# A change to a kernel

A Trainium2 kernel in raw Bass. Each change is traced through the code before it is run; then its result is given, and at the end why.

## The inputs

From the reference program:

~~~python
D_MODEL = 1024
BATCH = 1
SEQ = 1024
DEPTH = 1
HGRN_HEADS = 4
HGRN_DK = 128
HGRN_DV = 128
HGRN_WIDTH = HGRN_HEADS * HGRN_DK
CHUNK = 64
ATTN_HEADS = 8
ATTN_KV_HEADS = 2
ATTN_GROUP = ATTN_HEADS // ATTN_KV_HEADS
ATTN_HD = 64
ATTN_WIDTH = ATTN_HEADS * ATTN_HD
KV_WIDTH = ATTN_KV_HEADS * ATTN_HD
WINDOW = 128
BLOCK = 128
MIX_WIDTH = HGRN_HEADS * HGRN_DV + ATTN_WIDTH
PROJ_WIDTH = 4 * HGRN_WIDTH + ATTN_WIDTH + 2 * KV_WIDTH
SPLITS = [HGRN_WIDTH, 2 * HGRN_WIDTH, 3 * HGRN_WIDTH, 4 * HGRN_WIDTH,
          4 * HGRN_WIDTH + ATTN_WIDTH, 4 * HGRN_WIDTH + ATTN_WIDTH + KV_WIDTH]
D_FF = -(-8 * D_MODEL // (3 * 256)) * 256
EPS = 1e-6
NEG_INF = -1e30
kernel_name = "hymba_hgrn2_swa_sink_block"
_drawn_inputs = setup_inputs
def setup_inputs(seed: int = 0) -> dict:
    key = jax.random.key(seed)
    ks = jax.random.split(key, 14)
    f32 = jnp.float32
    nrm = lambda k, shape, scale: jax.random.normal(k, shape, f32) * scale
    return {
        "x": jax.random.normal(ks[0], (BATCH, SEQ, D_MODEL), f32),
        "norm1_gain": 1.0 + nrm(ks[1], (DEPTH, D_MODEL), 0.02),
        "w_in": nrm(ks[2], (DEPTH, D_MODEL, PROJ_WIDTH), D_MODEL ** -0.5),
        "hgrn_lb_logits": nrm(ks[3], (DEPTH + 1, HGRN_WIDTH), 0.5),
        "hgrn_out_gain": 1.0 + nrm(ks[4], (DEPTH, HGRN_DV), 0.02),
        "q_norm_gain": 1.0 + nrm(ks[5], (DEPTH, ATTN_HD), 0.02),
        "k_norm_gain": 1.0 + nrm(ks[6], (DEPTH, ATTN_HD), 0.02),
        "attn_sinks": nrm(ks[7], (DEPTH, ATTN_HEADS), 0.5),
        "w_out": nrm(ks[8], (DEPTH, MIX_WIDTH, D_MODEL), MIX_WIDTH ** -0.5),
        "norm2_gain": 1.0 + nrm(ks[9], (DEPTH, D_MODEL), 0.02),
        "w_ffn_gate": nrm(ks[10], (DEPTH, D_MODEL, D_FF), D_MODEL ** -0.5),
        "w_ffn_up": nrm(ks[11], (DEPTH, D_MODEL, D_FF), D_MODEL ** -0.5),
        "w_ffn_down": nrm(ks[12], (DEPTH, D_FF, D_MODEL), D_FF ** -0.5),
    }
def setup_inputs(seed=0):
    import zlib
    import numpy as np
    out = dict(_drawn_inputs(seed))
    spreads = {}
    factors = {'norm1_gain': 4.031,
     'hgrn_out_gain': 6.507,
     'q_norm_gain': 8.0,
     'k_norm_gain': 8.0,
     'attn_sinks': 64.0,
     'norm2_gain': 12.306}
    for name, (base, spread) in spreads.items():
        noise = np.random.default_rng([zlib.crc32(name.encode()), seed]).standard_normal(out[name].shape)
        drawn = base * np.exp(spread * noise) if base else spread * noise
        out[name] = __import__('jax').numpy.asarray(drawn.astype(out[name].dtype))
    for name, factor in factors.items():
        out[name] = (out[name] * factor).astype(out[name].dtype)
    return out
~~~

## The kernel

This version passes the check below. Parts that the changes do not touch are left out, as marked.

~~~python
from contextlib import ExitStack
import concourse.bass as bass
from concourse import mybir
ALU = mybir.AluOpType
ACT = mybir.ActivationFunctionType
AX = mybir.AxisListType
F32 = mybir.dt.float32
F32R = mybir.dt.float32r
BF16 = mybir.dt.bfloat16
I8 = mybir.dt.int8
P = 128
D = 1024
T = 1024
KT = D // P
HALF = 512
NH = 4
NC = T // P
HD = 64
AH, KVH = 8, 2
GRP = AH // KVH
VW = (NH * P + KVH * HD) // 2
# ... lines 22 to 26 left out
LEVELS = 6
# ... lines 28 to 32 left out
N_PROJ = 5 + 3 * NH
# ... lines 34 to 51 left out
def schedule():
    def proj(tiles):
        return [("P", 2 * u + half, part) for u in tiles for half in range(2) for part in range(4)]
# ... lines 55 to 66 left out
    def mix(dense, steps, lead=0):
# ... lines 68 to 88 left out
    order = [("W", 0), ("WL", 0), ("W", 1), ("WL", 1)]
# ... lines 90 to 106 left out
    steps = [visits[-1], [("HK", 0)], [("HQ", 0)], [("HS", 0), ("H2", 0)], [("HM", 0)], [("HD", 0)],
             [("LV", 0, 0), ("EB", 0)], [("LX", 0, 0), ("KT", 0)], [("KE", 0), ("LV", 0, 1), ("LV", 0, 2)]]
    order += mix(take(8 + H0_EXTRA), steps)
    for h in range(NH):
        last = h == NH - 1
        steps = []
# ... lines 113 to 116 left out
        steps[0] = [("LX", h, 1), ("LV", h, 3)] + steps[0] + [("HI", h)]
# ... lines 118 to 122 left out
        if last:
            steps[5] += [("MS", 6), ("ML", 6)]
            order += mix(take(n_p + 32 - taken[0]), steps)
        else:
            if h == NH - 2:
                for step in mix(take(n_p - taken[0]), steps[:LEVELS - 1]):
                    order += [step]
                    if step[:2] == ("P", 2 * N_PROJ - 1):
                        order += [("MS", step[2])] + ([("ML", step[2] - 1)] if step[2] else [])
                order += [("ML", 3)] + mix(take(TAIL), steps[LEVELS - 1:])
            else:
# ... lines 134 to 140 stand in the diff
            steps[4] += [("HM", h + 1)]
# ... lines 142 to 148 stand in the diff
                steps[7] += [("ML", 5)]
                order += mix(take(OUT_EARLY - TAIL), steps)
            else:
                order += mix(take(8 + OC_EXTRA), steps, lead=1)
    order += [step for _, step in due if step[0] == "W"] + [("XW", 0)]
    def oc(*c):
        return [("OC", NH - 1, i) for i in c]
    def o(*g):
        res = []
        for i in g:
            res += [("O", i, part) for part in range((2, 2, 1)[i // 16])] + [("E", i)]
        return res
# ... lines 161 to 169 stand in the diff
    order += part(27, 1) + [("NT", 0), ("NT", 1), ("OL", 0)] + part(28, 0) + [("NT", 2), ("OL", 1)] + part(28, 1)
    order += part(29, 0) + [("NT", 3), ("OL", 2)] + part(29, 1) + [("OL", 3)] + o(30) + [("NT", 4)] + o(31) + [("NA", 1)]
    order += [("NT", 5), ("OL", 4), ("NT", 6), ("OL", 5), ("NT", 7), ("OL", 6), ("OL", 7), ("C", "gate")]
    order += [("FG", 0, k) for k in range(4)] + [("SS", 1)] + [("FG", 0, k) for k in range(4, KT)]
    res = []
    for step in order:
# ... lines 176 to 179 left out
def build(nc, xT, wv, wproj, wo_a, wo_b, wo_c, wg, wu, wd, gain1, gain2, lbl, ogain, qgain, kgain, sinks, yT):
    ctx = ExitStack()
    with ctx:
        used = {}
        def at(name, kb, shape, dt=F32):
            return nc.alloc_sbuf_tensor_at(name, shape, dt, offset=16640 + int(kb * KB))
        def sem(name):
            return ctx.enter_context(nc.semaphore(name))
        ones = at("ones", 0, [P, P])
# ... lines 189 to 191 left out
        band = at("band", 1.5, [P, P])
        bandq = at("bandq", 2, [P, P], I8)
# ... lines 194 to 199 stand in the diff
        g1, g2 = small[:, 0:8], small[:, 8:16]
        lb_in = small[:, 16:24]
# ... lines 202 to 214 left out
        mhi0 = at("mhi0", 39, [P, 4, T], F32R)
        mlo0 = at("mlo0", 55, [P, 4, T], F32R)
# ... lines 217 to 222 stand in the diff
        att = at("att", 91, [P, 4, T])
        rec = at("rec", 107, [P, NH, T])
# ... lines 225 to 229 left out
        vraw = at("vraw", 147, [P, KT * VW])
        vhi = [at(f"vhi{i}", 157 + 10 * i, [P, KT * VW], F32R) for i in range(2)]
        vlo = [at(f"vlo{i}", 177 + 10 * i, [P, KT * VW], F32R) for i in range(2)]
# ... lines 233 to 240 left out
        pT = [at(f"pT{i}", kb, [P, 2, GRP * P]) for i, kb in enumerate((179.125, 175.125))]
# ... lines 242 to 246 left out
        M = [at("M0", 167, [P, T]), at("M1", 171, [P, T])]
        A = at("A", 175, [P, T])
        X0 = at("X0", 179, [P, T])
        KDT = at("KDT", 183, [P, NC, P])
# ... lines 251 to 256 stand in the diff
            return (X0, X0, rawf, M[0])[hh]
        wbhi = [at(f"wbhi{i}", kb, [P, 6 * P], F32R) for i, kb in enumerate((147, 159))]
        wblo = [at(f"wblo{i}", kb, [P, 6 * P], F32R) for i, kb in enumerate((195, 163))]
# ... lines 260 to 302 left out
        arlo = [[at(f"arlo{b}{i}", kb, [P, 4, 2 * P], F32R) for i, kb in enumerate(kbs)]
# ... lines 304 to 308 left out
        arhi = [[at(f"arhi{b}{i}", kb, [P, 4, 2 * P], F32R) for i, kb in enumerate(kbs)]
# ... lines 310 to 312 left out
        PIECE = ((0, 2), (2, 4), (4, 6), (6, 7))
# ... lines 314 to 317 left out
        ublo = [[at(f"ublo{r}{i}", kb, [P, PIECE[i][1] - PIECE[i][0], HALF], F32R) for i, kb in enumerate(kbs)]
                for r, kbs in enumerate(lo_kb)]
        ubhi = [[at(f"ubhi{r}{i}", kb, [P, PIECE[i][1] - PIECE[i][0], HALF], F32R) for i, kb in enumerate(kbs)]
                for r, kbs in enumerate(hi_kb)]
        yacc = [at(f"yacc{q}", kb, [P, 4, HALF]) for q, kb in enumerate((143, 127, 163, 47))]
# ... lines 323 to 325 left out
        ps = ctx.enter_context(nc.psum_tensor("ps", [P, 8, HALF], F32))
# ... lines 327 to 334 left out
        s_lb = sem("lb_step")
        s_lbact = sem("lb_exp_or_near_spread")
# ... lines 337 to 343 stand in the diff
        s_blk, s_ash, s_asl = sem("blk_ready"), sem("an_sq_hi"), sem("an_sq_lo")
        s_asq, s_ass, s_aln, s_ars, s_an = sem("an_sq"), sem("an_sum"), sem("an_ln"), sem("an_rstd"), sem("an_done")
# ... lines 346 to 351 left out
        s_sig, s_kq, s_lnf, s_scan, s_gm = sem("sigmoids"), sem("k_and_q"), sem("log_f"), sem("decay_sums"), sem("swish_g")
        s_eb, s_qi, s_e2, s_kd = sem("exp_b"), sem("qi"), sem("exp_tail"), sem("kd")
        s_kt, s_kte = sem("kd_t"), sem("kd_t_evac")
# ... lines 355 to 361 stand in the diff
        s_hst = [sem(f"h{x}_stored") for x in range(2)]
        s_nsq, s_nacc, s_nss, s_nln, s_nrs = (sem("n2_square"), sem("n2_added"), sem("n2_sum"), sem("n2_ln"),
# ... lines 364 to 386 left out
        s_ubhi, s_ublo = sem("hid_hi"), sem("hid_lo")
        s_dprod, s_dseedb, s_dseedc = sem("down_product"), sem("down_p1_in_b"), sem("down_p1p6_in_c")
        s_dadd, s_fold = sem("down_added"), sem("p5_folded")
        s_out = sem("y_out")
        order = schedule()
# ... lines 392 to 408 left out
        STAGES = FT // 2 + 1
        N = 2 * STAGES
# ... lines 411 to 415 left out
        def banks(g):
            return ((3, 4, 5, 6), (0, 1, 2, 7))[g % 2]
        def up_buffer(g):
            return (1, g // 2) if g % 2 == 0 else (0, (g + 1) // 2)
        def stage_pairs(s):
            return [j for j in (s - 1, s) if 0 <= j < STAGES - 1]
        def a_base(s):
            return 4 * s - 2 if s else 0
# ... lines 424 to 434 stand in the diff
        @block.sync
        def _(sp):
# ... lines 437 to 441 left out
            for k in range(2, KT):
                sp.dma_start(vraw[:, k * VW:(k + 1) * VW], wv[0, :, k * VW:(k + 1) * VW]).then_inc(s_vraw[k], 16)
# ... lines 444 to 539 left out
            for s in range(2, STAGES):
                n = 2 * s - 3
                unit = 3 <= s < STAGES - 1
                if unit:
                    if s == STAGES - 2:
                        sp.wait_ge(s_hidout, 16 * (GROUPS // 2))
                    sp.wait_ge(s_dprod, ddone[5, n])
                    unit_in(s, 0)
                sp.wait_ge(s_dprod, ddone[2, n])
                weights_in(s, 0, 3)
                if unit:
                    unit_in(s, 1)
                    sp.wait_ge(s_dprod, ddone[7, n])
                    unit_in(s, 2)
                sp.wait_ge(s_dprod, ddone[4, n])
# ... lines 555 to 557 left out
            yv = yT.rearrange("(k p) t -> k p t", p=P)
            for n in range(N - 4, N):
                q, m = n % 4, 4 * (n % 4 // 2) + n % 2
                if n < N - 1:
                    sp.wait_ge(s_dadd, dadded["C12", n])
                    sp.dma_start(yv[m, :, :].rearrange("p (x t) -> p x t", x=2), yacc[q][:, 0:2, :]).then_inc(s_out, 16)
                    sp.wait_ge(s_dadd, dadded["C21", n])
# ... lines 565 to 575 stand in the diff
                b, n_in = up_buffer(g)
                gw, uw, sw = graw[g % 2], uraw[b], s12[g % 2]
                pool.wait_ge(s_uraw[b], 16 * n_in)
                pool.wait_ge(s_graw[g % 2], 16 * ((g + 1) // 2))
                if g == 1:
                    pool.wait_ge(s_on, NH - 1 + 2)
                elif g == 2:
                    pool.wait_ge(s_lmm, 2 * LEVELS * NH)
# ... lines 584 to 586 left out
                nc.gpsimd.tensor_tensor(sw[:, 0:HALF], uw[:, 0:HALF], uw[:, HALF:D], ALU.add).then_inc(s_sum, 1)
                pool.wait_ge(s_sum, n + 1)
                nc.gpsimd.tensor_tensor(sw[:, HALF:D], sw[:, 0:HALF], gw[:, 0:HALF], ALU.subtract).then_inc(s_sum, 1)
                if g > 1:
                    pool.wait_ge(s_34lo, g - 1)
                nc.gpsimd.tensor_tensor(s34[:, 0:HALF], gw[:, 0:HALF], uw[:, 0:HALF], ALU.subtract).then_inc(s_sum, 1)
                pool.wait_ge(s_sum, n + 2)
                nc.gpsimd.tensor_tensor(s34[:, HALF:D], gw[:, HALF:D], sw[:, HALF:D], ALU.subtract).then_inc(s_sum, 1)
# ... lines 595 to 710 left out
            def down_sums(s):
# ... lines 712 to 737 left out
                for i in range(len(prs)):
                    r, m = araw[b][i], asum[b][i]
                    nc.gpsimd.tensor_tensor(m[:, 2, :], r[:, 2, :], m[:, 1, :], ALU.subtract).then_inc(s_asum, 1)
            def fold_p5(q):
                n = N - 8 + q
                pool.wait_ge(s_dadd, dadded["C22", n])
                nc.gpsimd.tensor_tensor(yacc[q][:, 1, :], yacc[q][:, 1, :], p5acc[q][:, :], ALU.add).then_inc(s_fold, 1)
                nc.gpsimd.tensor_tensor(yacc[q][:, 3, :], yacc[q][:, 3, :], p5acc[q][:, :], ALU.add).then_inc(s_fold, 1)
# ... lines 746 to 763 left out
        def _(act):
            nc.scalar.dma_start(g1, gain1).then_inc(s_g1, 16)
# ... lines 766 to 771 stand in the diff
                nc.scalar.activation(sq[:, 1 + k % 3 if k else 0, :], x[:, k, :], ACT.Square).then_inc(s_sq, 1)
            for k in range(KT):
                if k == 0:
                    act.wait_ge(s_g1, 32)
                    nc.scalar.activation(uhi[:, k, 0:HALF], x[:, k, 0:HALF], ACT.Copy, scale=g1[:, k:k + 1])\
                        .then_inc(s_uhi, 1)
                act.wait_ge(s_vraw[k], 16)
                nc.scalar.activation(vhi[0][:, k * VW:(k + 1) * VW], vraw[:, k * VW:(k + 1) * VW], ACT.Copy)\
                    .then_inc(s_vhi, 1)
                if k < 2:
                    if k:
                        act.wait_ge(s_x1a, 16)
                        nc.scalar.activation(uhi[:, k, 0:HALF], x[:, k, 0:HALF], ACT.Copy, scale=g1[:, k:k + 1])\
                            .then_inc(s_uhi, 1)
                    act.wait_ge(s_x[k], 16)
                    nc.scalar.activation(uhi[:, k, HALF:T], x[:, k, HALF:T], ACT.Copy, scale=g1[:, k:k + 1])\
                        .then_inc(s_uhi, 1)
                else:
                    act.wait_ge(s_x[k], 16)
                    nc.scalar.activation(uhi[:, k, :], x[:, k, :], ACT.Copy, scale=g1[:, k:k + 1]).then_inc(s_uhi, 1)
# ... lines 792 to 794 left out
            for i in range(KT):
                act.wait_ge(s_vraw[i], 32)
# ... lines 797 to 802 stand in the diff
            nc.scalar.activation(rtok, rtok, ACT.Exp, scale=-0.5).then_inc(s_rtok, 1)
            act.wait_ge(s_rtok, 2)
            def value_out(g):
                n, t = g // NC, g % NC
                act.wait_ge(s_vmm, g + 1)
                nc.scalar.activation(v[:, t, n * VW:(n + 1) * VW], ps[:, g % 8, 0:VW], ACT.Copy,
                                     scale=rtok[:, t:t + 1]).then_inc(s_vev, 1)
            def gate_hi(g):
                act.wait_ge(s_graw[g % 2], 16 * ((g + 1) // 2))
                nc.scalar.activation(ghi[g % 2][:, :], graw[g % 2][:, :], ACT.Copy).then_inc(s_ghi, 1)
            def s12_hi(g):
                act.wait_ge(s_sum, 4 * g - 2)
                nc.scalar.activation(s12hi[g % 2][:, :], s12[g % 2][:, :], ACT.Copy).then_inc(s_12hi, 1)
            def s34_hi(g):
# ... lines 817 to 819 left out
                nc.scalar.activation(s34hi[:, :], s34[:, :], ACT.Copy).then_inc(s_34hi, 1)
            def a22_hi(g):
# ... lines 822 to 825 left out
                nc.scalar.activation(ahi[:, :], uraw[b][:, HALF:D], ACT.Copy).then_inc(s_22hi, 1)
# ... lines 827 to 835 left out
            for step in order:
# ... lines 837 to 939 left out
                elif kind == "LV":
                    _, hh, lv = step
                    L = 2 << lv
                    act.wait_ge(s_lvs, LEVELS * hh + lv + 1)
                    if lv == 0:
# ... lines 945 to 947 left out
                        nc.scalar.activation(M[1][:, :], M[1][:, :], ACT.Exp, scale=-1.0).then_inc(s_lve, 1)
# ... lines 949 to 952 left out
                elif kind == "LM" and step[2] >= SHORT:
                    _, hh, lv = step
# ... lines 955 to 961 left out
                    act.wait_ge(s_lmm, 2 * (LEVELS * hh + lv + 1))
# ... lines 963 to 967 left out
                    else:
                        far = ps[0:HD, 3 + lv % 2, :].rearrange("p (c t) -> p c t", t=HD)
                        nc.scalar.activation(A3[0:HD, :, HD:P], far, ACT.Copy).then_inc(s_sprd, 1)
                elif kind == "OC":
                    _, hh, c = step
                    if c % 4 == 3:
                        x2 = c // 4
                        act.wait_ge(s_oc, NC * hh + c + 1)
# ... lines 976 to 986 stand in the diff
                    nc.scalar.activation(on_tmp(hh)[:, :], ps[:, 5:7, :], ACT.Ln, scale=1.0 / P, bias=eps)\
                        .then_inc(s_oln, 1)
                    act.wait_ge(s_oln, hh + 1)
                    nc.scalar.activation(on_tmp(hh)[:, :], on_tmp(hh)[:, :], ACT.Exp, scale=-0.5).then_inc(s_ors, 1)
                elif kind == "MS":
                    i = step[1]
                    if i < 4:
                        act.wait_ge(*((s_ufree, i + 1) if i < 3 else (s_pmm, 2 * N_PROJ)))
                        dst, src = mhi0[:, i, :], att[:, i, :]
                    else:
                        act.wait_ge(s_on, i - 3)
# ... lines 998 to 1009 stand in the diff
                    act.wait_ge(s_oss, 2 * NH - 2 + x2 + 1)
                    nc.scalar.activation(M[0][:, t], ps[:, 5 + x2, :], ACT.Ln, scale=1.0 / P, bias=eps).then_inc(s_oln, 1)
                    act.wait_ge(s_oln, NH - 1 + x2 + 1)
                    nc.scalar.activation(M[0][:, t], M[0][:, t], ACT.Exp, scale=-0.5).then_inc(s_ors, 1)
                elif kind == "NH":
                    x2 = step[1]
                    t = slice(x2 * HALF, (x2 + 1) * HALF)
                    act.wait_ge(s_on, NH - 1 + x2 + 1)
                    act.wait_ge(s_omm, 16)
                    nc.scalar.activation(mhi3[:, t], rec[:, NH - 1, t], ACT.Copy).then_inc(s_mhi, 1)
                elif kind == "XH":
                    act.wait_ge(s_w0[0], 16)
                    nc.scalar.activation(g0hi[:, :], g0raw[:, :], ACT.Copy).then_inc(s_w0hi, 1)
                    act.wait_ge(s_w0[1], 16)
                    nc.scalar.activation(u0hi[:, :], u0raw[:, :], ACT.Copy).then_inc(s_w0hi, 1)
                elif kind == "E" and step[1] >= 24:
                    m, x2 = out_tile(step[1])
# ... lines 1027 to 1032 stand in the diff
                elif kind == "OL":
                    i = step[1]
                    act.wait_ge(s_un, i + 1)
                    act.wait_ge(s_omm, o_no[39 if i < 4 else 31] + 1)
                    nc.scalar.activation(uhi_k[TILES[i]][:, :], h[:, 0, TILES[i], :], ACT.Copy).then_inc(s_ohi, 1)
                elif kind == "C":
                    gate_hi(1)
            def b12_hi(k):
                act.wait_ge(s_un, KT + k + 1)
                nc.scalar.activation(b12hi[:, k, :], h[:, 1, k, :], ACT.Copy).then_inc(s_b12hi, 1)
            def seed_b(g):
# ... lines 1044 to 1049 left out
                nc.scalar.activation(ps[:, b, :], ps[:, a, :], ACT.Copy).then_inc(s_seedb, 1)
            def seed_c(g):
# ... lines 1052 to 1057 left out
                nc.scalar.activation(ps[:, c, :], ps[:, b, :], ACT.Copy).then_inc(s_seedc, 1)
# ... lines 1059 to 1210 left out
        def _(pe):
            def three(out, whi_, wlo_, xhi_, xlo_, first, last, seeded=False):
                nc.tensor.matmul(out, whi_, xhi_, start=first, stop=False, skip_group_check=seeded)
                nc.tensor.matmul(out, whi_, xlo_, start=False, stop=False, skip_group_check=seeded)
                return nc.tensor.matmul(out, wlo_, xhi_, start=False, stop=last, skip_group_check=seeded)
            def value_part(g, k):
                n, t = g // NC, g % NC
# ... lines 1218 to 1223 stand in the diff
                pe.wait_ge(s_nacc, 7 * (x + 1))
                nc.tensor.matmul(ps[:, 4 + x, :], ones[:, :], nsq[x][0][:, :], start=True, stop=True).then_inc(s_nss, 1)
            def first_group(half, k):
                a, b, c, e = banks(0)
                t = k if half else TILES[k]
                w = slice(t * P, (t + 1) * P)
                if half == 0:
# ... lines 1231 to 1247 left out
            for k in range(KT):
                pe.wait_ge(s_vlo, k + 1)
                if k >= 2:
                    pe.wait_ge(s_ulo, k + 3)
                for g in range(V_FIRST):
                    if k < 2 and g % 4 == 0:
                        pe.wait_ge(s_ulo, 2 * k + g // 4 + 1)
# ... lines 1255 to 1257 left out
            pe.wait_ge(s_acc, KT - 1)
# ... lines 1259 to 1262 left out
            for step in order:
                kind = step[0]
                if kind == "V":
                    _, n, t = step
# ... lines 1267 to 1273 left out
                            pe.wait_ge(s_vlo, KT + k + 1)
                        mm = value_part(g, k)
# ... lines 1276 to 1284 stand in the diff
                    if part == 0:
                        if g < 3:
# ... lines 1287 to 1303 left out
                elif kind == "O":
                    _, g, part = step
# ... lines 1306 to 1308 left out
                    if part == 0:
                        if n < 3:
                            pe.wait_ge(s_pev, 2 * N_PROJ + n - 2)
# ... lines 1312 to 1415 left out
                elif kind == "LM":
                    _, hh, lv = step
# ... lines 1418 to 1423 left out
                    for c in range(NC):
# ... lines 1425 to 1428 left out
                        if c % 4 == 3:
                            mm.then_inc(s_lmm, 1)
                elif kind == "OC":
                    _, hh, c = step
                    if c == 0:
                        pe.wait_ge(s_sprd, SPRD0 + SPREAD * (hh + 1))
                        pe.wait_ge(s_qi, hh + 1)
                        pe.wait_ge(*((s_oln, hh) if hh else (s_attev, NC)))
                    if c > 1:
                        pe.wait_ge(s_st, NC * hh + c - 1)
                    cs = slice(c * P, (c + 1) * P)
# ... lines 1440 to 1444 left out
                    if c:
                        pe.wait_ge(s_st, NC * hh + c)
# ... lines 1447 to 1463 stand in the diff
                first = slice(k * P, (k + 1) * P)
                second = slice(HALF + k * P, HALF + (k + 1) * P)
# ... lines 1466 to 1512 left out
            def down_product(p, n):
                s, q = n // 2, n % 2
                prs = stage_pairs(s)
                a, b, c, e = banks(n)
                bank = {1: a, 2: a, 3: c, 4: b, 5: e, 6: b, 7: b}[p]
                wslot = {1: 0, 5: 1, 2: 2, 4: 3, 7: 4, 6: 5, 3: 6}[p]
                xslot = {1: 0, 5: 1, 6: 2, 2: 3, 3: 4, 7: 5, 4: 6}[p]
                piece = xslot // 2
                if p == 1:
                    pe.wait_ge(s_alo, a_base(s) + len(prs) + (s == 1))
                    if n >= 2:
                        pe.wait_ge(s_dadd, dadded["C11", n - 2])
                    else:
                        pe.wait_ge(s_sg1, LAST + n)
                elif p == 5:
                    if n >= 2:
                        pe.wait_ge(s_dadd, dadded["E", n - 2] if n < N - 2 else dadded["E22", n - 2])
                    else:
                        pe.wait_ge(s_p5s, LAST - 1 + n)
                elif p == 6:
                    pe.wait_ge(s_alo, a_base(s) + 2 * len(prs))
                    pe.wait_ge(s_dseedb, n + 1)
                elif p == 2:
                    pe.wait_ge(s_dseedb, n + 1)
                elif p in (3, 7):
                    pe.wait_ge(s_dseedc, n + 1)
                elif p == 4:
                    pe.wait_ge(s_dadd, dadded["C22", n])
                pe.wait_ge(s_ublo, 4 * max(prs) + piece + 1)
                w = slice(q * P, (q + 1) * P)
                for i, j in enumerate(prs):
                    wt_hi, wt_lo = ((arhi[s % 2][i][:, wslot, w], arlo[s % 2][i][:, wslot, w]) if wslot < 4 else
                                  (ashi[s % 2][i][:, wslot - 4, w], aslo[s % 2][i][:, wslot - 4, w]))
                    x = xslot - 2 * piece
                    mm = three(ps[:, bank, :], wt_hi, wt_lo, ubhi[j % 3][piece][:, x, :],
# ... lines 1548 to 1553 stand in the diff
            for p, g in products[1:-1]:
                product(p, g)
            for n in range(N):
                down_product(1, n)
                down_product(5, n)
                if n:
                    down_product(4, n - 1)
                else:
                    product(4, LAST)
                down_product(6, n)
                down_product(2, n)
                if n < N - 1:
                    down_product(3, n)
                    down_product(7, n)
# ... lines 1568 to 1574 stand in the diff
                dve.wait_ge(s_ghi, g)
                if g == 2:
                    dve.wait_ge(s_t2, 2)
                else:
                    dve.wait_ge(s_sum, 4 * g)
                nc.vector.tensor_tensor((glo2 if g == 2 else glo[g % 2])[:, :], graw[g % 2][:, :],
                                        ghi[g % 2][:, :].bitcast(F32), ALU.subtract).then_inc(s_glo, 1)
            def s12_lo(g):
                dve.wait_ge(s_12hi, g)
                dve.wait_ge(s_sum, 4 * g)
                nc.vector.tensor_tensor(s12lo[g % 2][:, :], s12[g % 2][:, :], s12hi[g % 2][:, :].bitcast(F32),
                                        ALU.subtract).then_inc(s_12lo, 1)
# ... lines 1587 to 1590 left out
            def a22_lo(g):
                dve.wait_ge(s_22hi, g)
                nc.vector.tensor_tensor(alo[:, :], uraw[up_buffer(g)[0]][:, HALF:D], ahi[:, :].bitcast(F32),
                                        ALU.subtract).then_inc(s_22lo, 1)
# ... lines 1595 to 1608 left out
            def square_add(k):
                dve.wait_ge(s_sq, k + 1)
                if k > 1:
                    dve.wait_ge(s_acc, k - 1)
                nc.vector.tensor_tensor(sqsum[:, :] if k == KT - 1 else sq[:, 0, :], sq[:, 0, :], sq[:, 1 + k % 3, :],
                                        ALU.add).then_inc(s_acc, 1)
            for k in range(KT):
                if k:
                    value_weights_lo(0, k)
                for i, cols in enumerate((slice(0, HALF), slice(HALF, T)) if k < 2 else (slice(0, T),)):
                    dve.wait_ge(s_uhi, 2 * k + i + 1 if k < 2 else k + 3)
                    nc.vector.scalar_tensor_tensor(ulo[:, k, cols], x[:, k, cols], g1[:, k:k + 1],
                                                   uhi[:, k, cols].bitcast(F32), ALU.mult, ALU.subtract).then_inc(s_ulo, 1)
# ... lines 1622 to 1630 left out
            nc.vector.tensor_tensor(lb_e.rearrange("p (r h) -> p r h", r=2), lb_in.rearrange("p (r h) -> p r h", r=2),
                                    lb_m.unsqueeze(1).broadcast_to([P, 2, 4]), ALU.subtract).then_inc(s_lb, 1)
# ... lines 1633 to 1638 stand in the diff
                    u = step[1]
                    dve.wait_ge(s_whi, u + 1)
                    n = unit_cols(u)
                    nc.vector.tensor_tensor(w_lo(u)[:, 0:n], wraw[u % 2][:, 0:n], w_hi(u)[:, 0:n].bitcast(F32),
                                            ALU.subtract).then_inc(s_wlo, 1)
                    if u == 1:
                        dve.wait_ge(s_lbact, 1)
                        nc.vector.tensor_tensor(lb_s, lb_e[:, 0:4], lb_e[:, 4:8], ALU.add).then_inc(s_lb, 1)
# ... lines 1647 to 1654 left out
                elif kind == "P" and step[2] == 3:
                    g = step[1]
                    u, half = g // 2, g % 2
                    cols = slice(half * HALF, (half + 1) * HALF)
# ... lines 1659 to 1673 left out
                elif kind == "E":
                    g = step[1]
                    m, half = out_tile(g)
# ... lines 1677 to 1769 left out
                elif kind == "LV" and step[2]:
                    _, hh, lv = step
# ... lines 1772 to 1785 left out
                elif kind == "LX":
                    _, hh, lv = step
                    L = 2 << lv
                    dve.wait_ge(s_lve, 2 * (LEVELS * hh + lv + 1))
                    if lv == 0:
# ... lines 1791 to 1795 left out
                        nc.vector.tensor_tensor(rec[:, hh, :], K[:, :], M[1][:, :], ALU.mult).then_inc(s_lvm, 1)
                        continue
                    if lv == 1:
                        dve.wait_ge(s_lvm, 2 * LEVELS * hh + 2)
                    else:
                        dve.wait_ge(s_lmm, 2 * (LEVELS * hh + lv - 1))
# ... lines 1802 to 1805 left out
                elif kind == "LM" and step[2] < SHORT:
                    _, hh, lv = step
                    dve.wait_ge(s_lmm, 2 * (LEVELS * hh + lv + 1))
# ... lines 1809 to 1815 left out
                elif kind == "OC":
                    _, hh, c = step
                    dve.wait_ge(s_kv, NC * hh + c + 1)
                    st = ps[:, (7, 4)[c % 2], 0:P]
                    if c:
                        dve.wait_ge(s_st, NC * hh + c)
                        nc.vector.scalar_tensor_tensor(S[:, (c + 1) % 2, :], S[:, c % 2, :], ebt[:, 8 * (hh % 2) + c:8 * (hh % 2) + c + 1], st,
                                                       ALU.mult, ALU.add).then_inc(s_st, 1)
# ... lines 1824 to 1829 stand in the diff
                        dve.wait_ge(s_ors, hh + 1)
                        nc.vector.scalar_tensor_tensor(rec[:, hh, :], rec[:, hh, :], og, on_tmp(hh)[:, :],
                                                       ALU.mult, ALU.mult).then_inc(s_on1, 1)
                    else:
                        dve.wait_ge(s_on1, hh + 1)
                        dve.wait_ge(s_gm, hh + 1)
                        nc.vector.tensor_tensor(rec[:, hh, :], rec[:, hh, :], rawg[hh % 2][:, :], ALU.mult)\
                            .then_inc(s_on, 1)
                elif kind == "ML":
# ... lines 1839 to 1844 left out
                    nc.vector.tensor_tensor(dst, src, hi.bitcast(F32), ALU.subtract).then_inc(s_mlo, 1)
                elif kind == "NX":
                    x2 = step[1]
                    t = slice(x2 * HALF, (x2 + 1) * HALF)
                    dve.wait_ge(s_ors, NH - 1 + x2 + 1)
                    nc.vector.scalar_tensor_tensor(rec[:, NH - 1, t], rec[:, NH - 1, t], og, M[0][:, t], ALU.mult,
                                                   ALU.mult).then_inc(s_on1, 1)
                    dve.wait_ge(s_on1, NH - 1 + x2 + 1)
                    dve.wait_ge(s_gm, NH)
                    nc.vector.tensor_tensor(rec[:, NH - 1, t], rec[:, NH - 1, t], rawg[(NH - 1) % 2][:, t], ALU.mult)\
                        .then_inc(s_on, 1)
                elif kind == "NY":
                    x2 = step[1]
# ... lines 1858 to 1921 left out
            def down_add(what, n):
                q = n % 4
                t = {"C11": 0, "C12": 1, "C21": 2, "C22": 3, "E12": 1, "E22": 3}[what]
                bank = banks(n)[{"C11": 0, "C12": 2, "C21": 1, "C22": 1, "E12": 3, "E22": 3}[what]]
                product = {"C11": 2, "C12": 3, "C21": 4, "C22": 7, "E12": 5, "E22": 5}[what]
                dve.wait_ge(s_dprod, ddone[product, n])
                if n < 4:
                    dve.wait_ge(s_yin[q], 32 + 64)
                elif what == "C12" and n >= N - 4:
                    dve.wait_ge(s_dadd, dadded["E12", n])
                elif what == "C22" and n >= N - 4:
                    dve.wait_ge(s_dadd, dadded["E22", n])
                elif n >= N - 4 and what in ("E12", "E22"):
                    dve.wait_ge(s_fold, 2 * q + 2)
                else:
                    dve.wait_ge(s_dadd, dadded[what, n - 4])
                nc.vector.tensor_tensor(yacc[q][:, t, :], ps[:, bank, :], yacc[q][:, t, :], ALU.add).then_inc(s_dadd, 1)
# ... lines 1939 to 2022 left out
            for s in range(1, STAGES):
# ... lines 2024 to 2059 left out
                down_add("C21", n)
                if n_next:
                    sums_lo(s + 1, 0)
                down_add("C11", n + 1)
                if s + 1 < STAGES:
# ... lines 2065 to 2071 stand in the diff
    import concourse.bacc as bacc
    from concourse.bass_utils import run_bass_kernel_spmd
    def tiles(w):
# ... lines 2075 to 2083 left out
    cols = [ak] + q_tiles
# ... lines 2085 to 2123 left out
~~~

## The check

Each version is built for the chip and then run in the instruction-level simulator with its race detector on. The run must end, and the outputs must be finite and agree with the reference within bounds. A version can fail by a data race, a semaphore race, a deadlock, NaN or inf, wrong values, a read of memory that it has not written, or a refusal by the build. The simulator fills memory that was never written with NaN and refuses most reads of bytes that still belong to an earlier tile.

## Change 1, to the kernel above

~~~diff
--- before.py
+++ after.py
@@ -134,7 +134,8 @@
                 order += mix(take(24 * (h + 2) - taken[0]), steps)
             order += [step for _, step in due if step[0] == "W"] + [("H1", h + 1)]
             due[:] = [(left, step) for left, step in due if step[0] != "W"]
-            steps = [[("OC", h, c)] for c in range(NC)] + [[("OS", h)]]
+            steps = [[("OC", h, c)] for c in range(NC)] + [[("OS", h, 1), ("OZ", h, 0)]]
+            steps[3] += [("OS", h, 0)]
             steps[1] += [("HK", h + 1)]
             steps[2] += [("HQ", h + 1)]
             steps[3] += [("HS", h + 1), ("H2", h + 1)]
@@ -142,7 +143,7 @@
             steps[5] += [("HD", h + 1)]
             steps[6] += [("LV", h + 1, 0), ("EB", h + 1)]
             steps[8] += [("LX", h + 1, 0), ("KT", h + 1)]
-            steps += [[("KE", h + 1), ("LV", h + 1, 1), ("LV", h + 1, 2)]]
+            steps += [[("KE", h + 1), ("LV", h + 1, 1), ("OZ", h, 1), ("LV", h + 1, 2)]]
             if h == NH - 2:
                 steps[5] += [("MS", 4)]
                 steps[6] += [("ML", 4), ("MS", 5)]
@@ -161,9 +162,10 @@
     def part(g, p):
         return [("O", g, p)] + ([("E", g)] if p else [])
     order += oc(0) + part(16, 0) + oc(1) + part(16, 1) + [("WL", N_PROJ + 5)] + oc(2) + [("W", N_PROJ + 6)] + part(17, 0)
-    order += oc(3) + [("NS", 0)] + part(17, 1) + oc(4) + part(18, 0) + [("WL", N_PROJ + 6)] + oc(5) + [("NM", 0), ("NL", 0)]
-    order += part(18, 1) + oc(6) + part(19, 0) + oc(7) + [("NS", 1)] + part(19, 1) + [("NX", 0), ("NH", 0)]
-    order += [("W", N_PROJ + 7)] + part(20, 0) + [("NY", 0)] + part(20, 1) + [("NM", 1), ("NL", 1), ("WL", N_PROJ + 7)]
+    order += oc(3) + [("OS", 3, 0)] + part(17, 1) + oc(4) + [("OZ", 3, 0)] + part(18, 0) + [("WL", N_PROJ + 6)] + oc(5)
+    order += [("NM", 0), ("NL", 0)] + part(18, 1) + oc(6) + part(19, 0) + oc(7) + [("OS", 3, 1)] + part(19, 1)
+    order += [("NX", 0), ("OZ", 3, 1), ("NH", 0), ("W", N_PROJ + 7)] + part(20, 0) + [("NY", 0)] + part(20, 1)
+    order += [("NM", 1), ("NL", 1), ("WL", N_PROJ + 7)]
     order += [("W", N_PROJ + 8)] + o(21) + part(22, 0) + [("NX", 1), ("NH", 1), ("XG", 1), ("XU", 1), ("XS", 1)]
     order += [("WL", N_PROJ + 8)] + part(22, 1) + [("NY", 1)] + o(23) + [("XH", 0)]
     order += o(*range(32, 40)) + [("NA", 0), ("XL", 0)] + o(24) + [("XL", 1)] + o(25, 26) + part(27, 0) + [("SS", 0)]
@@ -194,6 +196,7 @@
         lmask = at("lmask", 2.5, [P, SHORT, P], I8)
         smask = at("smask", 2.125, [P, SHORT, TILE], I8)
         near = at("near", 1, [P, NC, TILE])
+        onesr = at("onesr", 3, [P, P], F32R)
         scan_keep = at("scan_keep", 3.5, [P, T], BF16)
         S = at("S", 5.5, [P, 2, P])
         small = at("small", 6.5, [P, 120])
@@ -217,6 +220,8 @@
         v = at("v", 71, [P, NC, 2 * VW])
         sq = at("sq", 71, [P, 4, T])
         sqsum = at("sqsum", 91, [P, T])
+        sqhi, sqlo = at("sqhi", 99, [P, T], F32R), at("sqlo", 103, [P, T], F32R)
+        vr = at("vr", 71, [P, NC, 2 * VW], F32R)
         mhi3 = at("mhi3", 63, [P, T], F32R)
         mlo3 = at("mlo3", 67, [P, T], F32R)
         x = at("x", 91, [P, KT, T])
@@ -251,6 +256,9 @@
         rawf, rawq = at("rawf", 187, [P, T]), at("rawq", 191, [P, T])
         rawg = [at("rawg0", 195, [P, T]), at("rawg1", 199, [P, T])]
         rs = at("rs", 203, [P, T])
+        on_lo = [at(f"on_lo{i}", kb, [P, T], F32R) for i, kb in enumerate((179, 179, 187, 167))]
+        def on_hi(hh, x2):
+            return vr[:, 4 * x2:4 * x2 + 4, hh * P:(hh + 1) * P]
         def qi(hh):
             return rec[:, hh + 1, :] if hh < NH - 1 else X0[:, :]
         def on_tmp(hh):
@@ -337,7 +345,8 @@
         s_sprd, SPRD0 = s_lbact, 1
         s_sq, s_acc, s_ss, s_ln, s_rs = (sem("n1_square"), sem("n1_added"), sem("n1_sum"), sem("n1_ln"),
                                          sem("n1_rstd"))
-        s_uhi, s_ulo = sem("u_hi"), sem("u_lo")
+        s_uhi, s_ulo = sem("u_hi_or_ones_or_n1_sum_hi"), sem("u_lo_or_n1_sum_lo")
+        N_U = KT + 2
         s_rt, s_rtok = sem("rstd_t"), sem("rstd_by_token")
         s_vmm, s_vev = sem("value_group"), sem("value_evac")
         s_pmm, s_pev, s_ufree = sem("proj_group"), sem("proj_evac"), sem("u_tiles_free")
@@ -355,7 +364,8 @@
         s_mid = sem("block_middle")
         s_lvs, s_lve, s_lvm, s_lmm, s_cp = sem("lv_sub"), sem("lv_exp"), sem("lv_mul"), sem("lv_product"), sem("lv_kept")
         s_kv, s_oc, s_st, s_oev = sem("state_product"), sem("chunk_output"), sem("state"), sem("o_evac")
-        s_osq, s_oss, s_oln, s_ors, s_on1, s_on = (sem("o_square"), sem("o_sum"), sem("o_ln"), sem("o_rstd"),
+        s_osl = sem("o_square_lo")
+        s_osq, s_oss, s_oln, s_ors, s_on1, s_on = (sem("o_square_hi_and_full"), sem("o_sum"), sem("o_ln"), sem("o_rstd"),
                                                    sem("o_normed"), sem("o_done"))
         s_mhi, s_mlo = sem("mix_hi"), sem("mix_lo")
         s_omm, s_oadd = sem("out_group"), sem("out_added")
@@ -424,11 +434,11 @@
         ddone, dadded = {}, {}
         for n in range(N):
             last = n == N - 1
-            for p, i in [(1, n), (5, n), (4, n - 1), (6, n)] + [(p, n) for p in ((2, 7, 3, 4) if last else (2, 3, 7))]:
+            for p, i in [(1, n), (5, n), (4, n - 1), (6, n)] + [(p, n) for p in ((2, 7, 3, "4a", 4) if last else (2, 3, 7))]:
                 if i >= 0:
                     ddone[p, i] = len(ddone) + 1
             for what, i in ([("C22", n - 1)] + [(e, n) for e in (("E12", "E22") if n >= N - 4 else ("E",))]
-                            + [("C21", n - 1)] + [(c, n) for c in (("C11", "C22", "C12", "C21") if last else ("C11", "C12"))]):
+                            + [("C21", n - 1)] + [(c, n) for c in (("C11", "C22", "C12", "C21a", "C21") if last else ("C11", "C12"))]):
                 if i >= 0 and (what, i) not in dadded:
                     dadded[what, i] = len(dadded) + 1
         block = ctx.enter_context(nc.Block())
@@ -565,11 +575,15 @@
                     sp.dma_start(yv[m + 2, :, :].rearrange("p (x t) -> p x t", x=2), yacc[q][:, 2:4, :])\
                         .then_inc(s_out, 16)
                 else:
-                    for t, what in ((0, "C11"), (3, "C22"), (1, "C12"), (2, "C21")):
+                    for t, what in ((0, "C11"), (3, "C22"), (1, "C12")):
                         sp.wait_ge(s_dadd, dadded[what, n])
                         sp.dma_start(yv[m + 2 * (t // 2), :, (t % 2) * HALF:(t % 2 + 1) * HALF], yacc[q][:, t, :])\
                             .then_inc(s_out, 16)
-            sp.wait_ge(s_out, 16 * 10)
+                    for i, what in enumerate(("C21a", "C21")):
+                        cols = slice(i * HALF // 2, (i + 1) * HALF // 2)
+                        sp.wait_ge(s_dadd, dadded[what, n])
+                        sp.dma_start(yv[m + 2, :, cols], yacc[q][:, 2, cols]).then_inc(s_out, 16)
+            sp.wait_ge(s_out, 16 * 11)
         @block.gpsimd
         def _(pool):
             def weight_sums(g):
@@ -766,6 +780,16 @@
             nc.scalar.dma_start(vraw[:, 0:VW], wv[0, :, 0:VW]).then_inc(s_vraw[0], 16)
             nc.scalar.dma_start(vraw[:, VW:2 * VW], wv[0, :, VW:2 * VW]).then_inc(s_vraw[1], 16)
             nc.scalar.preload_act_table_set("natural_log_exp_and_others")
+            def square_halves(hh, x2):
+                t = slice(x2 * HALF, (x2 + 1) * HALF)
+                act.wait_ge(s_oev, 2 * hh + x2 + 1)
+                if hh == NH - 1:
+                    act.wait_ge(s_lmm, 2 * LEVELS * NH)
+                elif hh:
+                    act.wait_ge(*((s_on1, hh), (s_kq, 2 * NH - 1))[hh - 1])
+                nc.scalar.activation(on_hi(hh, x2), rec[:, hh, t].rearrange("p (c q) -> p c q", q=P), ACT.Square)\
+                    .then_inc(s_osq, 1)
+                nc.scalar.activation(on_tmp(hh)[:, t], rec[:, hh, t], ACT.Square).then_inc(s_osq, 1)
             def square(k):
                 if k >= 4:
                     act.wait_ge(s_acc, k - 3)
@@ -797,6 +821,9 @@
                 nc.scalar.activation(vhi[1][:, i * VW:(i + 1) * VW], vraw[:, i * VW:(i + 1) * VW], ACT.Copy)\
                     .then_inc(s_vhi, 1)
             act.wait_ge(s_pool0, 2)
+            nc.scalar.activation(onesr[:, :], ones[:, :], ACT.Copy).then_inc(s_uhi, 1)
+            act.wait_ge(s_acc, KT - 1)
+            nc.scalar.activation(sqhi[:, :], sqsum[:, :], ACT.Copy).then_inc(s_uhi, 1)
             act.wait_ge(s_rt, 1)
             nc.scalar.activation(rtok, ps[:, 6, VW:VW + NC], ACT.Ln, scale=1.0 / D, bias=eps).then_inc(s_rtok, 1)
             act.wait_ge(s_rtok, 1)
@@ -976,11 +1003,7 @@
                         nc.scalar.activation(rec[:, hh, x2 * HALF:(x2 + 1) * HALF], ps[:, 5 + x2, :], ACT.Copy)\
                             .then_inc(s_oev, 1)
                 elif kind == "OS":
-                    hh = step[1]
-                    act.wait_ge(s_oev, 2 * hh + 2)
-                    if hh:
-                        act.wait_ge(*((s_on1, hh), (s_kq, 2 * NH - 1))[hh - 1])
-                    nc.scalar.activation(on_tmp(hh)[:, :], rec[:, hh, :], ACT.Square).then_inc(s_osq, 1)
+                    square_halves(step[1], step[2])
                 elif kind == "ON":
                     hh = step[1]
                     act.wait_ge(s_oss, 2 * hh + 2)
@@ -998,12 +1021,6 @@
                         act.wait_ge(s_mlo, 4)
                         dst, src = mhi1[:, i - 4, :], rec[:, i - 4, :]
                     nc.scalar.activation(dst, src, ACT.Copy).then_inc(s_mhi, 1)
-                elif kind == "NS":
-                    x2 = step[1]
-                    t = slice(x2 * HALF, (x2 + 1) * HALF)
-                    act.wait_ge(s_oev, 2 * NH - 1 + x2)
-                    act.wait_ge(s_lmm, 2 * LEVELS * NH)
-                    nc.scalar.activation(M[0][:, t], rec[:, NH - 1, t], ACT.Square).then_inc(s_osq, 1)
                 elif kind == "NL":
                     x2 = step[1]
                     t = slice(x2 * HALF, (x2 + 1) * HALF)
@@ -1027,6 +1044,7 @@
                     act.wait_ge(s_oadd, o_no[step[1]] + 1)
                     if step[1] == 32:
                         act.wait_ge(s_oc, NC * NH)
+                        act.wait_ge(s_oss, 2 * NH)
                     nc.scalar.activation(nsq[x2][m][:, :], h[:, x2, m, :], ACT.Square).then_inc(s_nsq, 1)
                 elif kind == "SS":
                     norm_rstd(step[1])
@@ -1218,6 +1236,11 @@
                 tok, w = slice(t * P, (t + 1) * P), slice(k * VW, (k + 1) * VW)
                 return three(ps[:, g % 8, 0:VW], uhi[:, k, tok], ulo[:, k, tok], vhi[n][:, w], vlo[n][:, w],
                              k == 0, k == KT - 1)
+            def head_sum(hh, half):
+                pe.wait_ge(s_osl, 2 * hh + half + 1)
+                nc.tensor.matmul(ps[:, 5 + half, :], onesr[:, :], on_hi(hh, half), start=True, stop=False)
+                nc.tensor.matmul(ps[:, 5 + half, :], onesr[:, :], on_lo[hh][:, half * HALF:(half + 1) * HALF],
+                                 start=False, stop=True).then_inc(s_oss, 1)
             def norm_sum(x):
                 if x == 0:
                     pe.wait_ge(s_st, NH * NC)
@@ -1276,9 +1299,12 @@
                     mm.then_inc(s_vmm, 1)
                     if g == RS_AFTER:
                         pe.wait_ge(s_vev, NC)
+                        pe.wait_ge(s_ulo, N_U + 1)
                         for half in range(2):
-                            nc.tensor.matmul(ps[:, 6 + half, :], ones[:, :], sqsum[:, half * HALF:(half + 1) * HALF],
-                                             start=True, stop=True).then_inc(s_ss, 1)
+                            cols = slice(half * HALF, (half + 1) * HALF)
+                            nc.tensor.matmul(ps[:, 6 + half, :], onesr[:, :], sqhi[:, cols], start=True, stop=False)
+                            nc.tensor.matmul(ps[:, 6 + half, :], onesr[:, :], sqlo[:, cols], start=False, stop=True)\
+                                .then_inc(s_ss, 1)
                 elif kind == "P":
                     _, g, part = step
                     u, half = g // 2, g % 2
@@ -1447,17 +1473,10 @@
                         mm = nc.tensor.matmul(out, S[:, c % 2, :], qi(hh)[:, cs], start=False, stop=True)
                     mm.then_inc(s_oc, 1)
                 elif kind == "OM":
-                    hh = step[1]
-                    pe.wait_ge(s_osq, hh + 1)
                     for half in range(2):
-                        nc.tensor.matmul(ps[:, 5 + half, :], ones[:, :],
-                                         on_tmp(hh)[:, half * HALF:(half + 1) * HALF],
-                                         start=True, stop=True).then_inc(s_oss, 1)
+                        head_sum(step[1], half)
                 elif kind == "NM":
-                    half = step[1]
-                    pe.wait_ge(s_osq, NH - 1 + half + 1)
-                    nc.tensor.matmul(ps[:, 5 + half, :], ones[:, :], M[0][:, half * HALF:(half + 1) * HALF],
-                                     start=True, stop=True).then_inc(s_oss, 1)
+                    head_sum(NH - 1, step[1])
             def product_part(p, g, k):
                 a, b, c, e = banks(g)
                 bank = {1: a, 2: a, 3: c, 4: b, 5: e, 6: b, 7: b}[p]
@@ -1548,6 +1567,17 @@
                                ublo[j % 3][piece][:, x, :], p in (1, 5) and i == 0, i == len(prs) - 1,
                                seeded=p not in (1, 5))
                 mm.then_inc(s_dprod, 1)
+            def down_product_4_by_halves(n):
+                s, q = n // 2, n % 2
+                (j,) = stage_pairs(s)
+                b = banks(n)[1]
+                w = slice(q * P, (q + 1) * P)
+                pe.wait_ge(s_dadd, dadded["C22", n])
+                pe.wait_ge(s_ublo, 4 * j + 4)
+                for i in range(2):
+                    cols = slice(i * HALF // 2, (i + 1) * HALF // 2)
+                    three(ps[:, b, cols], arhi[s % 2][0][:, 3, w], arlo[s % 2][0][:, 3, w], ubhi[j % 3][3][:, 0, cols],
+                          ublo[j % 3][3][:, 0, cols], False, True, seeded=True).then_inc(s_dprod, 1)
             product(*products[0])
             for k in range(KT):
                 first_group(1, k)
@@ -1568,7 +1598,7 @@
                 else:
                     down_product(7, n)
                     down_product(3, n)
-                    down_product(4, n)
+                    down_product_4_by_halves(n)
         @block.vector
         def _(dve):
             def gate_lo(g):
@@ -1633,6 +1663,8 @@
             nc.vector.tensor_scalar(qg, qg, HD ** -0.5, None, ALU.mult)
             for i in range(KT):
                 value_weights_lo(1, i)
+            dve.wait_ge(s_uhi, N_U + 2)
+            nc.vector.tensor_tensor(sqlo[:, :], sqsum[:, :], sqhi[:, :].bitcast(F32), ALU.subtract).then_inc(s_ulo, 1)
             for step in order:
                 kind = step[0]
                 if kind == "WL":
@@ -1824,6 +1856,13 @@
                     else:
                         dve.wait_ge(s_eb, 2 * hh + 2)
                         nc.vector.tensor_copy(S[:, 1, :], st).then_inc(s_st, 1)
+                elif kind == "OZ":
+                    _, hh, x2 = step
+                    t = slice(x2 * HALF, (x2 + 1) * HALF)
+                    dve.wait_ge(s_osq, 2 * (2 * hh + x2 + 1))
+                    nc.vector.tensor_tensor(on_lo[hh][:, t].rearrange("p (c q) -> p c q", q=P),
+                                            on_tmp(hh)[:, t].rearrange("p (c q) -> p c q", q=P),
+                                            on_hi(hh, x2).bitcast(F32), ALU.subtract).then_inc(s_osl, 1)
                 elif kind == "OX":
                     _, hh, part = step
                     if part == 0:
@@ -2065,7 +2104,12 @@
                     down_add("C12", n + 1)
             down_add("C22", N - 1)
             down_add("C12", N - 1)
-            down_add("C21", N - 1)
+            for i, what in enumerate(("C21a", "C21")):
+                cols = slice(i * HALF // 2, (i + 1) * HALF // 2)
+                acc = yacc[(N - 1) % 4][:, 2, cols]
+                dve.wait_ge(s_dprod, ddone[("4a", 4)[i], N - 1])
+                dve.wait_ge(s_dadd, dadded["C21", N - 5])
+                nc.vector.tensor_tensor(acc, ps[:, banks(N - 1)[1], cols], acc, ALU.add).then_inc(s_dadd, 1)
 def kernel(x, norm1_gain, w_in, hgrn_lb_logits, hgrn_out_gain, q_norm_gain, k_norm_gain, attn_sinks, w_out,
            norm2_gain, w_ffn_gate, w_ffn_up, w_ffn_down):
     import numpy as np
~~~

### Trace

1. Inventory, in diff order.
- `schedule()`: `("OS", h)` becomes `("OS", h, 0)` in step 3 and `("OS", h, 1)` in step 8. `("OZ", h, x2)` goes into steps 8 and 9. For head 3, NS is renamed OS and OZ is added.
- New SBUF: `onesr` at 3, `sqhi` at 99, `sqlo` at 103, `vr` over `v` at 71, and `on_lo` at 179, 179, 187, 167.
- Semaphores: `s_uhi` and `s_ulo` are extended past `N_U`, `s_osq` is re-counted, and `s_osl` is new.
- `ddone` gains `"4a"`, `dadded` gains `"C21a"`, and the last output goes out as two DMAs with a final wait of `16 * 11`.
- ACT: `square_halves`, the copies into `onesr` and `sqhi`, and one extra wait on `s_oss` at E 32.
- PE: `head_sum`, hi/lo norm-1 sums in banks 6 and 7, and `down_product_4_by_halves` in bank `banks(n)[1]`.
- DVE: `sqlo`, OZ, and the last C21 in two halves of 256 columns.

2. Does `onesr` fit? It is 128*4 = 512 B, so it covers 3 to 3.5, and `scan_keep` starts at 3.5. `lmask` starts at 2.5 with SHORT*128 B. `smask` must end by 2.5. `near` fits 1 to 2 with TILE = 32, and `smask`, from 2.125, takes SHORT*32 B. `lmask` stays below 3 for SHORT up to 4. SHORT itself is left out.

3. Norm-1 counts. `s_uhi` gets 2+2+6 = 10 in the k loop, `onesr` makes 11 and `sqhi` makes 12. DVE waits for `N_U + 2` = 12 and then raises `s_ulo` from 10 to 11. PE waits for `N_U + 1` = 11, which therefore covers `onesr`, `sqhi` and `sqlo`. Earlier waits reach only 10. These agree.

4. Do `sqhi` and `sqlo` damage `x`? They lie over `x[:,2,:]` (99 to 103) and `x[:,3,:]` (103 to 107). ACT waits `s_acc` at 7 and has issued its own reads of x before that. DVE reads x for `ulo`, and `sqlo` waits `s_uhi` at `N_U + 2`, which ACT raises only after its wait for `s_acc` at 7. The place of the last `square_add` relative to the `ulo` loop is left out. `sqsum` already lies over `x[:,0,:]` with the same producer, which does not prove this case, but nothing printed contradicts it.

5. Is head hh's part of `v` finished when `on_hi` overwrites it? `on_hi(0,0)` is chunks 0..3, columns 0..127. It waits `s_oev` >= 1, which follows `s_oc` >= 4. In PE step c, the wait `s_st, NC * hh + c - 1` frees the state bank and stands before the wait `s_st, NC * hh + c`, so the kv product of chunk 3 appears to precede the output product that raises `s_oc` to 4. The kv line itself is left out. For (3,1), `s_oev` 8 follows `s_oc` 32. Attention's columns 512..639 are untouched. The later reuse through `nsq` now waits `s_oss` >= 8, after the last PE read of `on_hi`. Other reusers of 71 to 91 are left out.

6. OS and OZ counts. Each `square_halves` adds 2. OZ(0,0) waits 2, OZ(1,1) waits 8, OZ(3,1) waits 16, and the totals are 16. `s_osl` rises by one each, and `head_sum(1,1)` waits 4, `head_sum(3,1)` waits 8. `s_oss` still rises by two per head, so NL's wait for 2*NH-1+x2 holds. OZ(3,0) precedes NM 0 in the order. NX 0 precedes OZ(3,1) but depends only on half 0, so there is no cycle. Banks 5 and 6 are rewritten only after OZ, which follows `s_oev`.

7. Is the temporary free at the earlier OS? For head 0, X0 overlaps `pT0`. `s_oc` follows the PE wait on `s_attev` 8. For head 1 the wait is `s_on1` >= 1, after the last read of X0 for head 0. For head 2 it is rawf after `s_kq` >= 7. For head 3 it is M0 after all 48 of `s_lmm`. Whether HS, H2 or HD of the next head uses X0 or rawf is left out, so that stays open. OZ writes `on_lo` exactly over the full squares, element for element, in fp32 at the same addresses, which is an in-place operation without a shift.

8. Operand forms: the F32R copies are written by ACT and DVE as F32R outputs. `on_hi` as moving operand is [128, 4, 128], which is 512 columns with unit inner step, into one bank. Its partitions come from dim 0. The 3-D operand against a 2-D output holds the same element count.

9. Tail counts. For the last n, `ddone` is numbered 2, 7, 3, "4a", 4, matching PE's calls 7, 3 and two increments apart from 2 before them. `dadded` is C11, C22, C12, C21a, C21, matching DVE. Output DMAs: three values of n times 2 = 6, plus 3, plus 2 = 11, matching `16 * 11`. `(j,) = stage_pairs(STAGES - 1)` yields one element, STAGES-2. The `ublo` wait 4*j+4 equals piece 3.

10. Tail bank use. PE runs i = 0: three matmuls into `ps[:, b, 0:256]`, then the increment "4a". It goes straight to i = 1: three matmuls into `ps[:, b, 256:512]`. The only waits, `s_dadd` C22 and `s_ublo`, stand before the loop. N = 2*STAGES is even, so N-1 is odd and b = banks(odd)[1] = 1.

11. What does DVE do meanwhile? It waits `ddone["4a", N-1]` and then `dadded["C21", N-5]`, long met. It then reads `ps[:, banks(N - 1)[1], 0:256]`, which is bank 1, all 128 partitions. That read is released exactly when PE begins the second group in bank 1, also on all partitions. Can anything hold PE back? No wait on C21a exists on PE, and DVE does not wait for product 4 before C21a. So a TensorE write and a VectorE read of one bank and quadrant are unordered.

12. Do the disjoint columns excuse it? The Trainium skill's PSUM page says that they do not: two engines on one bank and quadrant collide at any address, disjoint columns included, with no arbitration, and the guard must be by bank. Before the change, product 4 finished the whole bank before C21 read it. The neighbouring waits keep that rule too: C22 reads bank 1 before product 4 starts there, by `dadded["C22", n]`.

13. Is overlap real or only possible? Three matmuls of 256 columns follow immediately, and nothing orders the DVE read of 256 elements against them, so the two streams can run together. The second half, "C21", waits for the final product and is ordered.

14. Weighing: counts, SBUF overlays and numerics close as far as printed; the early X0/rawf writes and other users of 71 to 91 remain partly unseen. The fault expected first is the bank-1 collision between the second half of product 4 and the C21a add. The remaining doubt is whether the check judges PSUM by bank or by bytes; by bytes the version would pass. The forecast is a PSUM bank conflict, reported as a data race.

Verdict before the run: it fails with a data race (chance of passing: 35 in 100).

### Result

The version failed with a data race.

~~~text
PsumBankConflict: PSUM bank conflict (core 0): DVE READ(ps) and the earlier PE WRITE(ps) both use PSUM bank 1, partitions 0-31, and nothing orders them: the earlier instruction is PE instruction #5512 and engine DVE is only synchronized with PE instructions through #5509.
Prior Instruction I-9699 :  PE Matmult out=[dt.float32@ps_set+768:[[4096, 128], [1, 256]]] in=[dt.float32r@ubhi13_271_set+256:[[512, 128], [1, 256]], dt.float32r@arlo10_222_set+896:[[1024, 128], [1, 128]]] start_tensor_calc=False stop_tensor_calc=True tile_size=(128, 128) tile_position=(0, 0)  update:S[down_product]++1
Current Instruction I-11852 : DVE TensorTensor wait:S[down_added]>=102 out=[dt.float32@yacc3_279_set+1024:[[2048, 128], [1, 256]]] in=[dt.float32@ps_set+512:[[4096, 128], [1, 256]], dt.float32@yacc3_279_set+1024:[[2048, 128], [1, 256]]] op=AluOpType.add  update:S[down_added]++1
~~~

## Trying a fix

Steps 10 to 12 found this. The write at `ps_set+768` is the second half's PE #5512; the read at `ps_set+512` is the C21a add, synchronized only through #5509. A repair can order that read before the second half; a PE wait does so and keeps both halves.

~~~diff
--- before.py
+++ after.py
@@ -1579,4 +1579,6 @@
                     three(ps[:, b, cols], arhi[s % 2][0][:, 3, w], arlo[s % 2][0][:, 3, w], ubhi[j % 3][3][:, 0, cols],
                           ublo[j % 3][3][:, 0, cols], False, True, seeded=True).then_inc(s_dprod, 1)
+                if i == 0:
+                    pe.wait_ge(s_dadd, dadded["C21a", n])
             product(*products[0])
             for k in range(KT):
~~~

The C21a add waits only for "4a" and older work, so the new PE wait after the first half closes no cycle. Its read of bank 1 then precedes all three matmuls of the second half, and C21 still waits for product 4. No count changes: `dadded` numbers C21a just before C21, as DVE raises it. The fault showed in the last adds, so little code remains to hide another; the untested output values are the remaining risk. Chance of passing: 88 in 100.

The patched version failed with a data race.

~~~text
PsumBankConflict: PSUM bank conflict (core 0): DVE READ(ps) and the earlier PE WRITE(ps) both use PSUM bank 1, partitions 0-31, and nothing orders them: the earlier instruction is PE instruction #5512 and engine DVE is only synchronized with PE instructions through #5509. Two engines may not access one 2048-byte PSUM bank within the same 32-partition quadrant at the same time, reads included and whether or not their bytes overlap (here partitions 0-127 on PE and 0-127 on DVE): the bank is one single-ported RAM per partition and the hardware does not arbitrate. On trn2 the NEFF runs to completion and NRT reports TRAINIUM_NC_ERROR_TYPE_PSUM_COLLISION (NRT_EXEC_COMPLETED_WITH_ERR, code 1004), a colliding read can return corrupted data and a colliding Activation or DVE write is mostly dropped; measured for every pairing of a PE write, an Activation read or write and a DVE read or write in one block, clean across quadrants and across banks. Order the two with a semaphore wait, or put them on different banks. (neuron-cc's scheduler fences such pairs, in a pass concourse does not run; Tile 
~~~

### A second try, on top of the first

The first try's cause stands, but its patch fell short. The added `if i == 0:` sits at the indentation of `for i in range(2):`, so it is tested once, after the loop, when i is 1, and no wait is issued. The program is unchanged, which is why PE #5512 and #5509 return. The message is cut and the current instruction is missing; it is likely still the C21a read of bank 1. A repair by that wait has to put it inside the loop, after the first half's three matmuls and before the second half's. The awaited count is C21a's: C21 of N-5 is 102, as the first message confirms, and counting on through N-1 gives 124 for C21a and 125 for C21.

~~~diff
--- before.py
+++ after.py
@@ -1579,6 +1579,6 @@
                     three(ps[:, b, cols], arhi[s % 2][0][:, 3, w], arlo[s % 2][0][:, 3, w], ubhi[j % 3][3][:, 0, cols],
                           ublo[j % 3][3][:, 0, cols], False, True, seeded=True).then_inc(s_dprod, 1)
-                if i == 0:
-                    pe.wait_ge(s_dadd, dadded["C21a", n])
+                    if i == 0:
+                        pe.wait_ge(s_dadd, dadded["C21a", n])
             product(*products[0])
             for k in range(KT):
~~~

With the wait inside the loop, PE issues the first half, raises "4a", and holds the second half until the C21a add has finished reading bank 1. That add waits only for "4a" and older adds, so no cycle forms, and no increment is added. C21 still waits for the full product. The risk left is an add counted differently in the left-out DVE lines, or wrong values, which neither failing run reached. Chance of passing: 88 in 100.

The patched version passed the check.

The run confirms that the conflict is gone and that the outputs meet the bounds; the patched version was not run on a chip. The wait in the loop cures the fault: PE issues the second half only after the C21a add has read the bank. It gives up the overlap of that add with the second half's matmuls, while both halves and the separate output DMAs stay. No other printed place shows the same slip.

## Why change 1 failed

The rule that decides is on the Trainium skill's PSUM page: order two engines by bank and quadrant, not by address, so disjoint columns do not excuse the read.

Before the change, `down_product(4, n)` raised `s_dprod` once, after the whole product, and `down_add("C21", N - 1)` waited for it.

A chip would be exposed too: by that page, such an overlap raises `PSUM_COLLISION`, status 1004, and the read can return wrong data.

The trace in hindsight. The forecast was right. Steps 10 to 12 decided it and hold. The result settles step 14's doubt: the checker judges by bank, not by bytes. The patched version's pass keeps `onesr`, `sqhi`, `sqlo`, the split squares, `head_sum` and the halved tail, so the doubts left in steps 2, 4, 5 and 7 gave the simulator no failure; that says nothing about a chip. Step 2 supposed values of TILE and SHORT, which are left out. In step 4 the words "the same producer" fit `sqlo` alone: DVE writes `sqsum` and `sqlo`, but ACT writes `sqhi`. Steps 4, 5 and 7 rested partly on left-out lines: the last `square_add`, the kv product, and the other users of X0, rawf and 71 to 91.

To carry over. When a PSUM product is split so that another engine can evacuate its first part early, check whether the later part still writes the same bank in a 32-partition quadrant that this read touches. If it does, the reader of the first part needs an order against that later write as well, even with disjoint columns.
